# A change to a kernel

A Trainium2 kernel in raw Bass. Each change is traced through the code before it is run; then its result is given, and at the end why.

## The inputs

From the reference program:

~~~python
D_MODEL = 1024
BATCH = 1
SEQ = 512
DEPTH = 1
N_HEADS = 8
HEAD_DIM = 64
N_KV_GROUPS = 2
HEADS_PER_GROUP = N_HEADS // N_KV_GROUPS
ATTN_WIDTH = N_HEADS * HEAD_DIM
KV_WIDTH = N_KV_GROUPS * HEAD_DIM
CMP_BLOCK = 32
CMP_STRIDE = 16
CMP_HIDDEN = 128
SEL_BLOCK = 64
SEL_TOP = 16
WINDOW = 512
Q_CHUNK = 64
FORCE_BONUS = 1.0e4
NEG_INF = -1.0e30
CONV_CH = 512
CONV_WIDTH = 31
FFN_DIM = 2816
FFN_CONV_WIDTH = 3
NORM_EPS = 1e-6
IN_SIZES = (ATTN_WIDTH, KV_WIDTH, KV_WIDTH, KV_WIDTH, KV_WIDTH, KV_WIDTH, KV_WIDTH,
            3 * N_HEADS, 2 * CONV_CH, 2 * D_MODEL)
N_IN = sum(IN_SIZES)
MIX_WIDTH = D_MODEL
ATTN_HEAD_DIM = 64
ATTN_WIDTH_2 = MIX_WIDTH // 2
ATTN_HEADS = ATTN_WIDTH_2 // ATTN_HEAD_DIM
ATTN_KV_HEADS = ATTN_HEADS // 4
ATTN_KV_WIDTH = ATTN_KV_HEADS * ATTN_HEAD_DIM
WINDOW_2 = 128
ATTN_BLOCK = 128
HGRN_KEY_DIM = 128
HGRN_WIDTH = MIX_WIDTH - ATTN_WIDTH_2
HGRN_HEADS = HGRN_WIDTH // HGRN_KEY_DIM
HGRN_VAL_DIM = HGRN_WIDTH // HGRN_HEADS
N_MOD = 6
def setup_inputs(seed=0):
    out = dict(first_inputs(seed))
    for name, value in second_inputs(seed + 1).items():
        if name != "x":
            out[name + "_2"] = value
    return out
def setup_inputs(seed=0):
    import zlib
    import numpy as np
    out = dict(_drawn_inputs(seed))
    spreads = {}
    factors = {'cmp_pe_k': 8.0,
     'cmp_pe_v': 2.763,
     'conv_dw_b': 3.592,
     'conv_ln_g': 2.725,
     'conv_ln_b': 7.485,
     'ffn_dw_b': 3.975,
     'mix_norm_g_2': 4.079,
     'b_in_2': 3.925,
     'attn_sinks_2': 64.0,
     'attn_out_g_2': 23.265,
     'hgrn_lb_logits_2': 8.0,
     'hgrn_out_g_2': 7.863,
     'ffn_norm_g_2': 3.659,
     'conv_b_2': 26.377}
    for name, (base, spread) in spreads.items():
        noise = np.random.default_rng([zlib.crc32(name.encode()), seed]).standard_normal(out[name].shape)
        drawn = base * np.exp(spread * noise) if base else spread * noise
        out[name] = __import__('jax').numpy.asarray(drawn.astype(out[name].dtype))
    for name, factor in factors.items():
        out[name] = (out[name] * factor).astype(out[name].dtype)
    return out
~~~

## The kernel

This version passes the check below. Parts that the changes do not touch are left out, as marked.

~~~python
import numpy as np
import concourse.bass as bass
from concourse import mybir
from contextlib import ExitStack
F32 = mybir.dt.float32
F32R = mybir.dt.float32r
U8 = mybir.dt.uint8
ALU = mybir.AluOpType
ACT = mybir.ActivationFunctionType
AX = mybir.AxisListType
P = 128
D = 1024
T = 512
KD = D // P
QT = T // P
HEADS = 8
DH = 64
PAIRS = HEADS // 2
# ... lines 19 to 23 left out
FFN = 2816
FT = FFN // P
# ... lines 26 to 30 left out
HG = 4
NMOD = 6
LEVELS = [1, 2, 4, 8, 16, 32, 64]
S_CMP, S_Q, S_K, S_V, S_U, S_MERGE = 0, 2, 6, 8, 10, 18
S_ATTN, S_CONV, S_OUT, S_UP, S_DOWN = 34, 42, 50, 58, 102
S_FH, S_QH, S_IH, S_Q2, S_KV2, S_GH = 126, 130, 134, 138, 142, 144
S_OUT2, S_UP2, S_DOWN2, S_END = 148, 156, 200, 224
ADA_EARLY = 6
# ... lines 39 to 41 left out
CHUNKS = [(1, (h,), None) for h in range(HG)]
# ... lines 43 to 72 left out
def evacuations():
    bank, freed = {}, {}
# ... lines 75 to 77 left out
        freed[s] = (who, count[who])
# ... lines 79 to 109 left out
def build(nc, a, out):
    where, n_small = small_rows()
    BANK, FREED = evacuations()
    NSM = (n_small + P - 1) // P
    ctx = ExitStack()
    with ctx:
# ... lines 116 to 125 left out
        def sem(name):
            return nc.alloc_semaphore(name)
        raw = [sb(f"raw{i}", [P, 2048]) for i in range(2)]
        w_hi = [sb(f"w_hi{i}", [P, 8, P], F32R) for i in range(4)]
        w_lo = [sb(f"w_lo{i}", [P, 8, P], F32R) for i in range(4)]
        xT = sb("xT", [P, KD, T])
        h_hi = sb("h_hi", [P, KD, T], F32R)
        h_lo = sb("h_lo", [P, KD, T], F32R)
        ident = sb("ident", [P, P])
        ones = sb("ones", [P, P])
        small = sb("small", [P, NSM, P])
        sm = small[:, :, :].rearrange("p a b -> p (a b)")
        rstd = sb("rstd", [P, T])
        sq = sb("sq", [P, 2, T])
        hn = sb("hn", [P, 2, T])
        mod = sb("mod", [P, NMOD * KD])
        gain2 = sb("gain2", [P, 2, KD])
# ... lines 143 to 146 left out
        eps_t = sb("eps_t", [P, 1])
# ... lines 148 to 226 left out
        ps = [nc.alloc_psum_tensor(f"ps{i}", [P, 512], F32) for i in range(8)]
        raw_in = [sem(f"raw_in{i}") for i in range(2)]
        hi_done, lo_done, tile_done = sem("hi_done"), sem("lo_done"), sem("tile_done")
        freed = {"act": sem("freed_by_act"), "dve": sem("freed_by_dve")}
# ... lines 231 to 233 left out
        misc_loaded = sem("misc_loaded")
        consts = sem("consts")
        x_turned, x_copied = sem("x_turned"), sem("x_copied")
# ... lines 237 to 242 stand in the diff
            sem("hid_done"), sem("hid_copied"), sem("gelu_parts"), sem("gelu_done"))
        cmp_kv_done, cmp_kv_copied = sem("cmp_kv_done"), sem("cmp_kv_copied")
        wg_split_hi, wg_split, gate_done, gate_ready = sem("wg_split_hi"), sem("wg_split"), sem("gate_done"), sem("gate_ready")
# ... lines 246 to 256 left out
        merged, m_hi, m_lo = sem("merged"), sem("m_hi"), sem("m_lo")
# ... lines 258 to 283 left out
        def col(name, i=0, n=1):
            at = where[name][0]
            return sm[:, at + i:at + i + n] if isinstance(i, int) else sm[:, bass.ds(i + at, n)]
# ... lines 287 to 290 left out
        def two_columns(w, cols, u, width=P):
            dst = raw[u % 2][:, :].rearrange("p (k n) -> p k n", k=KD)
# ... lines 293 to 295 left out
        def paired_rows(w, c0, u, nk_dst=PAIRS, more=None):
            dst = raw[u % 2][:, 0:nk_dst * 256].rearrange("p (k n) -> p k n", k=nk_dst)
# ... lines 298 to 354 left out
        DEPTH_OF = {s: (4 if S_ATTN <= s < S_OUT else
                        PARTS[(s - (S_DOWN if s < S_FH else S_DOWN2)) // 2 % 3][1]
                        if S_DOWN <= s < S_FH or s >= S_DOWN2 else KD) for s in range(S_END)}
        def wait_bank(eng, s, shift=0):
            prev = max((t for t in range(s) if BANK[t] == BANK[s] and t in FREED), default=None)
            if prev is not None:
                who, n = FREED[prev]
                eng.wait_ge(freed[who], n + shift)
        def x_ready(eng, norm, k):
# ... lines 364 to 379 stand in the diff
        def small_dmas(eng, which):
            flat = rows[:, :, :]
            def put(name, rows_ap, c0=0, c1=P, n=None):
# ... lines 383 to 474 left out
        def _(sp):
# ... lines 476 to 542 left out
        def _(pool):
# ... lines 544 to 568 left out
            def lo(s, slot=None, count=None):
                pool.wait_ge(hi_done, s + 1 if count is None else count)
                slot = s if slot is None else slot
                nk = 8 if count is not None else DEPTH_OF[s]
                part = raw[slot // 2 % 2][:, 0:nk * 256].rearrange("p (k n) -> p k n", k=nk)
                pool.tensor_tensor(w_lo[slot % 4][:, 0:nk, :], part[:, :, slot % 2 * P:(slot % 2 + 1) * P],
                                   w_hi[slot % 4][:, 0:nk, :].bitcast(F32), ALU.subtract).then_inc(lo_done, 1)
            def norm_lo(norm):
                for k in range(1, KD, 2):
                    pool.wait_ge(n_hi, HN_BASE[norm] + k + 1)
                    pool.tensor_tensor(h_lo[:, k, :], normed_tile(norm, k), h_hi[:, k, :].bitcast(F32),
                                       ALU.subtract).then_inc(n_lo[1], 1)
            for s in range(S_UP + 4):
# ... lines 582 to 588 stand in the diff
            for s in range(S_DOWN, S_Q2):
                lo(s)
                if s == S_FH + 3:
                    norm_lo(3)
# ... lines 593 to 599 stand in the diff
            for s in range(S_DOWN2, S_END):
                lo(s)
        @block.scalar
        def _(act):
# ... lines 604 to 608 left out
            def hi(s):
                if s >= S_END:
                    return
                u = s // 2
                act.wait_ge(raw_in[u % 2], RAW_COUNT[u])
                if s >= 4:
                    act.wait_ge(tile_done, s - 3)
                nk = DEPTH_OF[s]
                part = raw[u % 2][:, 0:nk * 256].rearrange("p (k n) -> p k n", k=nk)
                act.activation(w_hi[s % 4][:, 0:nk, :], part[:, :, s % 2 * P:(s % 2 + 1) * P],
                               ACT.Copy).then_inc(hi_done, 1)
            def evac(s, dst, func=ACT.Copy, src=None, **kw):
                act.wait_ge(tile_done, s + 1)
                act.activation(dst, ps[BANK[s]][:, :] if src is None else src, func, **kw).then_inc(freed["act"], 1)
            def load_sqrt():
                act.activation(scratch[:, :], eps_t[:, :], ACT.Sqrt)
            def square(norm, k):
                x_ready(act, norm, k)
# ... lines 627 to 637 stand in the diff
                    t = normed_tile(norm, k)
                    if shift is None:
                        act.activation(h_hi[:, k, :], t, ACT.Copy).then_inc(n_hi, 1)
                    elif k % 2 == 0:
# ... lines 642 to 648 stand in the diff
            act.dma_start(w2[:, 1, :], a["cmp_v_w2"][0]).then_inc(misc_loaded, 16)
            act.dma_start(sinks[:, 0, :], a["attn_sinks_2"].to_broadcast([P, HEADS])).then_inc(misc_loaded, 16)
            act.dma_start(wg[:, :, :], k_tiles(w_in, 0, KD, 1280, 24)).then_inc(wg_loaded, 16)
            act.wait_ge(consts, 1)
            load_sqrt()
            for k in range(KD):
                square(0, k)
            root(0)
# ... lines 657 to 660 left out
            act.activation(cond[:, :], col("c_2", 0, KD), ACT.Silu).then_inc(cond_ready, 1)
            act.activation(nq_bias[:, :], col("bq", 0, PAIRS), ACT.Copy, scale=-SCALE).then_inc(cond_ready, 1)
# ... lines 663 to 665 left out
            for h in range(HEADS):
                g, i = divmod(h, PAIRS)
                dst = cbias[:, g * 16:(g + 1) * 16, :].rearrange("p (t i) n -> p t i n", i=PAIRS)[:, :, i, :]
# ... lines 669 to 705 left out
            def head_bias(n):
                i, g, _ = ITEMS[n * QT]
# ... lines 708 to 759 left out
            for c in range(CC):
                act.wait_ge(ln_norm, c + 1)
                act.activation(acc[:, c, :], acc[:, c, :], ACT.Silu, scale=col("conv_ln_g", c),
                               bias=col("conv_ln_b", c)).then_inc(cv_ready, 1)
                act.wait_ge(cv_ready, c + 1)
                act.activation(cv_hi[:, c, :], acc[:, c, :], ACT.Copy).then_inc(cv_hi_done, 1)
                hi(S_CONV + c)
            for c in range(2, 4):
                x = mg[:, c * 4:(c + 1) * 4, :]
                act.wait_ge(freed["act"], FREED[S_MERGE + 4 * c + 3][1])
                act.activation(x, x, ACT.Sigmoid).then_inc(gate_sig, 1)
            for s in range(S_CONV, S_OUT):
                hi(s + 4)
# ... lines 773 to 785 stand in the diff
                done0 = FREED[s0][1]
                with act.Fori(0, FT // 2) as i:
                    act.activation(scratch[:, :], eps_t[:, :], ACT.Silu)
                    for j in range(4):
                        half, t = j // 2, j % 2
                        s = s0 + 4 + j
                        u = s // 2
                        act.wait_ge(raw_in[u % 2], i * 16 + RAW_COUNT[u])
                        act.wait_ge(tile_done, i * 4 + (s - 3))
                        part = raw[u % 2][:, :].rearrange("p (k n) -> p k n", k=KD)
                        act.activation(w_hi[s % 4][:, :, :], part[:, :, s % 2 * P:(s % 2 + 1) * P],
                                       ACT.Copy).then_inc(hi_done, 1)
                        if half == 0 or not second:
# ... lines 799 to 801 left out
                            act.activation((ua, uv)[half][:, t, :], ps[BANK[s0 + j]][:, :], ACT.Identity,
                                           scale=col(wname, m + 2 * wide), bias=col(bname, m)).then_inc(biased, 1)
# ... lines 804 to 810 left out
            def act_down(s0, norm):
                for n in range(25):
                    if n >= 5 and n % 6 in (5, 0):
                        k = (n - 5) // 6 * 2 + (n % 6 == 0)
                        square(norm, k)
                        if norm == 2:
# ... lines 817 to 819 left out
                            act.activation(hn[:, k % 2, :], xT[:, k, :], ACT.Square,
                                           scale=col("final_g", k)).then_inc(squared2, 1)
# ... lines 822 to 850 left out
            for j in range(NI + 2):
                if j < NI:
# ... lines 853 to 859 left out
                    act.activation(stat[:, 22 + r:23 + r], stat[:, 18 + r:19 + r], ACT.Exp,
                                   bias=sinks[:, 0, h:h + 1]).then_inc(e2_done, 1)
# ... lines 862 to 869 left out
                if c is not None:
                    heads, _ = CHUNKS[c][1:]
                    act.wait_ge(chunk_done, c + 1)
                    bank = ps[CHUNK_BANK[c % 2]]
                    if CHUNKS[c][0] == 128:
                        dst = off[:, heads[0]:heads[0] + 2, 0:256]
                        src = bank[:, :].rearrange("p (h n) -> p h n", h=2)
                    else:
                        dst, src = off[:, heads[0], 256:768], bank[:, :]
# ... lines 879 to 904 left out
            for i in range(2, PAIRS):
                act.wait_ge(o2_copied, i + 1)
                act.activation(sq[:, i % 2, :], q2T[:, i, :], ACT.Square).then_inc(n2_sq, 1)
            load_sqrt()
            act.wait_ge(n2_sum, PAIRS)
            act.activation(rstd[:, :], ps[7][:, :], ACT.Sqrt, scale=1.0 / CONV_CH, bias=eps_t[:, 0:1]).then_inc(n2_root, 1)
            act.wait_ge(r_inv, 2 * HG)
            act.activation(kd[:, :, :], kd[:, :, :], ACT.Sqrt).then_inc(r_root, 1)
            act.wait_ge(freed["act"], FREED[S_GH + 3][1])
            act.activation(hgo[:, :, :], hgo[:, :, :], ACT.Silu).then_inc(gate2_silu, 1)
            for i in range(PAIRS):
                act.wait_ge(n2_norm, i + 1)
                act.activation(h_hi[:, i, :], q2T[:, i, :], ACT.Copy).then_inc(n2_hi, 1)
# ... lines 918 to 930 stand in the diff
            act.activation(stat[:, 0:QT], ps[7][:, 0:QT], ACT.Sqrt, scale=1.0 / D, bias=eps_t[:, 0:1]).then_inc(y_root, 1)
            act.wait_ge(y_inv, 1)
            act.wait_ge(y_turned, 1)
            for t in range(QT):
                act.activation(y_out[:, t, 0:512], ps[Y_BANK[0][t]][:, :], ACT.Copy,
                               scale=stat[:, QT + t:QT + t + 1]).then_inc(y_copied[0], 1)
        @block.vector
        def _(dve):
# ... lines 939 to 943 left out
            def norm(n, gain, shift=None, first=None):
                dve.wait_ge(rooted, ROOT[n])
                dve.reciprocal(rstd[:, :], rstd[:, :]).then_inc(inverted, 1)
                dve.wait_ge(inverted, ROOT[n])
                if first is not None:
                    first()
                b = HN_BASE[n]
                back = 2 if n == 3 else 4
                for k in range(KD + back // 2):
                    if k < KD:
                        if k >= back:
                            lo_ready(dve, n, k - back)
                        dve.scalar_tensor_tensor(out=normed_tile(n, k), in0=xT[:, k, :], scalar=gain(k), in1=rstd[:, :],
                                                 op0=ALU.mult, op1=ALU.mult).then_inc(normed, 1)
                    m = k - back // 2
                    if m >= 0 and m % 2 == 0:
                        dve.wait_ge(n_hi, b + m + 1)
                        if shift is None:
                            ins = dve.tensor_tensor(h_lo[:, m, :], normed_tile(n, m), h_hi[:, m, :].bitcast(F32),
                                                    ALU.subtract)
                        else:
                            ins = dve.scalar_tensor_tensor(out=h_lo[:, m, :], in0=normed_tile(n, m), scalar=shift(m),
# ... lines 966 to 971 stand in the diff
            def take_small():
                dve.wait_ge(small_turned, 1)
                n = min(512, NSM * P)
# ... lines 975 to 977 left out
            norm(0, lambda k: col("norm1_g", k), first=take_small)
            l0, l1 = col("hgrn_lb_logits_2", 0, HG), col("hgrn_lb_logits_2", HG, HG)
            link(dve.tensor_tensor(lower[:, 2, :], l0, l1, ALU.max))
            dve.tensor_tensor(lower[:, 0, :], l0, lower[:, 2, :], ALU.subtract)
            dve.tensor_tensor(lower[:, 1, :], l1, lower[:, 2, :], ALU.subtract).then_inc(lb_max, 1)
# ... lines 983 to 991 left out
            for n in range(2):
                dve.wait_ge(tile_done, n + 1)
                src = ps[BANK[n]]
# ... lines 995 to 1052 left out
            def tap(n):
                c, m = n % CC, n // CC
                src = z[:, c, m:m + T]
# ... lines 1056 to 1129 left out
            for m in range(KD + 1):
# ... lines 1131 to 1138 left out
                if m:
                    dve.wait_ge(m_hi, m)
                    dve.tensor_tensor(h_lo[:, m - 1, :], mg[:, m - 1, :], h_hi[:, m - 1, :].bitcast(F32),
                                      ALU.subtract).then_inc(m_lo, 1)
            def ada_reduce(n, loaded, i=None):
                buf = n % 2
                count = lambda v: v if i is None else i * 2 + v
                dve.wait_ge(ada_in[buf], loaded)
                dve.tensor_tensor(ada[buf][:, :, :], ada[buf][:, :, :],
                                  cond[:, :].unsqueeze(2).to_broadcast([P, KD, P]), ALU.mult).then_inc(ada_scaled, 1)
                dve.wait_ge(ada_scaled, count(n + 1))
                if n >= 2:
                    dve.wait_ge(ada_done, count(n - 1))
# ... lines 1152 to 1164 stand in the diff
                per = 2 if second else 4
                dve.sem_inc(g_lo_done, 2)
                with dve.Fori(0, FT // 2) as i:
                    for j in range(4):
                        half, t = j // 2, j % 2
                        src = ps[BANK[s0 + j]]
                        if half and second:
                            dve.wait_ge(silu_done, i * 2 + (FT + t + 1))
                            dve.wait_ge(tile_done, i * 4 + (s0 + j + 1))
                            dve.tensor_tensor(uv[:, t, :], src[:, :], ua[:, t, :], ALU.mult).then_inc(freed["dve"], 1)
# ... lines 1175 to 1203 left out
            for n in range(24):
                if n % 6 >= 4:
                    k = n // 6 * 2 + n % 2
                    dve.wait_ge(tile_done, S_DOWN + n + 1)
                    dve.tensor_tensor(xT[:, k, :], ps[BANK[S_DOWN + n]][:, :], xT[:, k, :],
                                      ALU.add).then_inc(freed["dve"], 1)
                m = ADA_EARLY + ADA_UP + n
                if m < NMOD * KD:
                    ada_reduce(m, 16 * (m // 2 + 1))
            dve.wait_ge(ada_done, NMOD * KD)
            link(dve.tensor_tensor(mod[:, :], ps[6][:, 0:NMOD * KD], col("ada_b_2", 0, NMOD * KD), ALU.add))
            for n, (name, c) in enumerate((("mix_norm_g_2", KD), ("ffn_norm_g_2", 4 * KD))):
# ... lines 1216 to 1222 stand in the diff
            dve.scalar_tensor_tensor(out=rstd[:, :], in0=ps[5][:, :], scalar=1.0 / D, in1=sq[:, 0, :],
                                     op0=ALU.mult, op1=ALU.add).then_inc(mean_ready, 1)
            norm(3, lambda k: gain2[:, 0, k:k + 1], lambda k: mod[:, k:k + 1])
            dve.wait_ge(rooted, ROOT[2])
            dve.reciprocal(sq[:, 1, :], sq[:, 1, :]).then_inc(inverted, 1)
            dve.wait_ge(inverted, ROOT[2])
            for k in range(KD):
                dve.scalar_tensor_tensor(out=xT[:, k, :], in0=xT[:, k, :], scalar=col("final_g", k), in1=sq[:, 1, :],
                                         op0=ALU.mult, op1=ALU.mult).then_inc(x2_ready, 1)
            for h in range(HG):
                dve.wait_ge(freed["act"], FREED[S_FH + h][1])
                dve.tensor_scalar(hf[:, h, :], hf[:, h, :], lower[:, 3, h:h + 1], lower[:, 2, h:h + 1],
                                  ALU.mult, ALU.add).then_inc(f_ready, 1)
# ... lines 1236 to 1243 left out
            def scale_queries(n):
# ... lines 1245 to 1247 left out
                dst = qd[n % 2][:, :, :].rearrange("p h t -> p (h t)").rearrange("p (m c) -> p m c", c=b)
# ... lines 1249 to 1270 left out
            def take_scores(c):
# ... lines 1272 to 1279 left out
                else:
                    half = HG * T // (2 * kind) // 2
# ... lines 1282 to 1284 left out
                    dve.copy_predicated(by_tile(pairs_of(hs, kind)[:, m0:m0 + half, 1, :]),
# ... lines 1286 to 1288 left out
            def hgrn_step(c):
                take_scores(c)
                if c + 2 < SUMMED_CHUNKS:
                    multiply(c + 2)
                n = CHUNKS[c][2]
# ... lines 1294 to 1301 stand in the diff
            dve.wait_ge(q_scaled, 1)
            dve.wait_ge(setup2, 1)
            for s in range(S_Q2, S_GH):
# ... lines 1305 to 1308 left out
            for j in range(NI + 2):
                if j < NI:
# ... lines 1311 to 1319 left out
                    link(dve.tensor_tensor_reduce(out=sc2[:, r, 0:L], in0=ps[4 + r][:, 0:L], in1=dist2[:, 2 * P - L:],
                                                  scale=1.0, scalar=3.0e38, op0=ALU.add, op1=ALU.min,
# ... lines 1322 to 1345 left out
            for i in range(PAIRS + 1):
                if i < PAIRS:
                    dve.scalar_tensor_tensor(out=q2T[:, i, :], in0=q2T[:, i, :], scalar=col("attn_out_g_2", i),
                                             in1=rstd[:, :], op0=ALU.mult, op1=ALU.mult).then_inc(n2_norm, 1)
                if i:
                    dve.wait_ge(n2_hi, i)
                    dve.tensor_tensor(h_lo[:, i - 1, :], q2T[:, i - 1, :], h_hi[:, i - 1, :].bitcast(F32),
                                      ALU.subtract).then_inc(n2_lo, 1)
            dve.wait_ge(gate2_silu, 1)
            for hd in range(HG):
                dve.wait_ge(r_scaled, hd + 1)
                dve.scalar_tensor_tensor(out=hq[:, hd, :], in0=hq[:, hd, :], scalar=col("hgrn_out_g_2", hd),
                                         in1=hgo[:, hd, :], op0=ALU.mult, op1=ALU.mult).then_inc(r_norm, 1)
            for hd in range(2, HG):
# ... lines 1360 to 1373 stand in the diff
                dve.wait_ge(squared, SQ_BASE[5] + k + 1)
                if k:
                    if k >= 2:
                        dve.wait_ge(squares_added, k - 1)
                    dve.tensor_tensor(hn[:, 0, :], sq[:, 0, :] if k == 1 else hn[:, 0, :], sq[:, k % 2, :],
                                      ALU.add).then_inc(squares_added, 1)
                dve.wait_ge(freed["dve"], FREED[S_DOWN2 + k // 2 * 6 + 4 + k % 2][1])
                dve.tensor_scalar(xT[:, k, :], xT[:, k, :], col("final_norm_g_2", k), None, ALU.mult).then_inc(y_ready, 1)
            dve.wait_ge(y_root, 1)
            dve.reciprocal(stat[:, QT:2 * QT], stat[:, 0:QT]).then_inc(y_inv, 1)
# ... lines 1384 to 1389 left out
        def _(pe):
            def split_product(out_ap, w, wl, x, xl, first, last):
                pe.matmul(out_ap, w, x, start=first, stop=False)
                pe.matmul(out_ap, w, xl, start=False, stop=False)
                return pe.matmul(out_ap, wl, x, start=False, stop=last)
            def tile(s, x, xl, k0=0, first=True, last=True, part=(0, None), ready=None, signal=True):
                nk = DEPTH_OF[s]
                lo_k, hi_k = part[0], nk if part[1] is None else part[1]
                if lo_k == 0:
                    pe.wait_ge(lo_done, s + 1)
                    if first:
                        wait_bank(pe, s)
                for k in range(lo_k, hi_k):
                    if ready is not None:
                        ready(k0 + k)
                    ins = split_product(ps[BANK[s]][:, :], w_hi[s % 4][:, k, :], w_lo[s % 4][:, k, :],
# ... lines 1406 to 1411 stand in the diff
            def norm_sum(n, k):
                pe.wait_ge(squared, SQ_BASE[n] + k + 1)
                pe.matmul(ps[7][:, :], ones[:, :], sq[:, k % 2, :], start=k == 0, stop=k == KD - 1).then_inc(summed, 1)
                if n == 2:
                    pe.wait_ge(squared2, k + 1)
                    pe.matmul(ps[5][:, :], ones[:, :], hn[:, k % 2, :], start=k == 0, stop=k == KD - 1).then_inc(summed2, 1)
            def parts(sem, base=0):
                return lambda k: pe.wait_ge(sem, base + k + 1)
            def normed_parts(norm):
# ... lines 1421 to 1548 left out
            tile(S_ATTN, att_hi, att_lo, ready=parts(att_lo_done))
            for c in range(CC):
                pe.wait_ge(ln_sq, c + 1)
                pe.matmul(ps[5][:, :], ones[:, :], sq[:, c % 2, :], start=c == 0, stop=c == CC - 1).then_inc(ln_sqsum, 1)
            for s in range(S_ATTN + 1, S_CONV):
                tile(s, att_hi, att_lo)
            for s in range(S_CONV, S_OUT):
                tile(s, cv_hi, cv_lo, ready=parts(cv_lo_done) if s == S_CONV else None)
            def ada_tile(n, buf, count):
# ... lines 1558 to 1588 stand in the diff
                for t in ts:
                    for k in ks:
                        ins = pe.transpose(ps[Y_BANK[half][t]][:, k % 4 * P:(k % 4 + 1) * P], xT[:, k, t * P:(t + 1) * P],
                                           ident[:, :])
                    if ks[-1] % 4 == 3:
                        if half or t == QT - 1:
                            ins.then_inc(y_turned, 1)
            def down(s0, second):
                norm = 5 if second else 2
                for n in range(24):
# ... lines 1599 to 1605 left out
                    tile(s, g_hi, g_lo, k0, first=n // 2 % 3 == 0, last=n // 2 % 3 == 2,
                         ready=parts(g_lo_done, second * (FT + 2) + 2) if n in (0, 2, 4) else None)
# ... lines 1608 to 1674 left out
            for j in range(NI + 2):
# ... lines 1676 to 1720 left out
                if hd is not None:
# ... lines 1722 to 1724 left out
                    pe.matmul(ps[R_BANK][:, :], ones[:, :], sq[:, hd % 2, :], start=True, stop=True).then_inc(r_sum, 1)
            pe.wait_ge(av_copied, HG)
            for i in range(PAIRS):
                pe.wait_ge(n2_sq, i + 1)
# ... lines 1729 to 1741 stand in the diff
                ins = pe.matmul(ps[7][:, t:t + 1], hn[:, 0, t * P:(t + 1) * P], ones[:, 0:1], start=True, stop=True)
            ins.then_inc(y_sum, 1)
            turn_output(1, range(4, KD), range(QT - 1))
            pe.wait_ge(y_root, 1)
            turn_output(1, range(4, KD), range(QT - 1, QT))
INPUTS = ["x", "norm1_g", "w_in", "cmp_pe_k", "cmp_pe_v", "cmp_k_w1", "cmp_k_w2", "cmp_v_w1", "cmp_v_w2",
          "w_attn_br", "conv_dw_w", "conv_dw_b", "conv_ln_g", "conv_ln_b", "w_conv_br", "w_out", "norm2_g",
# ... lines 1749 to 1763 left out
~~~

## The check

Each version is built for the chip and then run in the instruction-level simulator with its race detector on. The run must end, and the outputs must be finite and agree with the reference within bounds. A version can fail by a data race, a semaphore race, a deadlock, NaN or inf, wrong values, a read of memory that it has not written, or a refusal by the build. The simulator fills memory that was never written with NaN and refuses most reads of bytes that still belong to an earlier tile. The race detector takes semaphore waits and drains, with what follows from them, as order. Queue order serves between TensorE's matmuls and transposes, except in the row-tile case below; on another engine it does not order a compute instruction's write after an earlier compute instruction's read, whatever the distance. It also counts as data races, when nothing orders them, two engines on one PSUM bank and 32-partition quadrant, reads included; two matmuls from different row tiles of one tiling mode into one bank and quadrant; and two Pool instructions in which different Q7 cores both read or both write the same 16 partitions, the cores being counted from each operand's start partition. A wait on an engine's compute instruction covers its earlier compute instructions. Most reads of SBUF or PSUM bytes last written under another tensor's name are refused, padding included.

## Change 1, to the kernel above

~~~diff
--- before.py
+++ after.py
@@ -237,6 +237,7 @@
         small_turned, small_ready = sem("small_turned"), sem("small_ready")
         squared, summed, rooted, inverted = sem("squared"), sem("summed"), sem("rooted"), sem("inverted")
         normed, n_hi = sem("normed"), sem("n_hi")
+        half_done, x_half, half_added, half_lo = sem("half_done"), sem("x_half"), sem("half_added"), sem("half_lo")
         n_lo = [sem("n_lo_even"), sem("n_lo_odd")]
         squared2, summed2, mean_ready, shifted = sem("squared2"), sem("summed2"), sem("mean_ready"), sem("shifted")
         hid_done, hid_copied, gelu_parts, gelu_done = (
@@ -364,16 +365,27 @@
             if norm == 0:
                 eng.wait_ge(x_copied, k + 1)
             else:
-                s = {1: S_OUT + k, 4: S_OUT2 + k,
-                     2: S_DOWN + k // 2 * 6 + 4 + k % 2, 5: S_DOWN2 + k // 2 * 6 + 4 + k % 2}[norm]
+                s = {2: S_DOWN + k // 2 * 6 + 4 + k % 2, 5: S_DOWN2 + k // 2 * 6 + 4 + k % 2}[norm]
                 eng.wait_ge(freed["dve"], FREED[s][1])
-        SQ_BASE = {0: 0, 1: 8, 2: 16, 4: 24, 5: 32}
-        HN_BASE = {0: 0, 1: 8, 3: 16, 4: 24}
-        ROOT = {0: 1, 1: 2, 3: 3, 2: 4, 4: 5, 5: 6}
+        HALF = T // 2
+        COLS = [slice(0, HALF), slice(HALF, T)]
+        SPLIT_FROM = [S_OUT, S_OUT2]
+        SQUARES, PIECES = 12, 2 * KD
+        SQ_BASE, HALF_SQ = {0: 0, 2: KD + SQUARES, 5: 2 * KD + 2 * SQUARES}, [KD, 2 * KD + SQUARES]
+        SUM_BASE, HALF_SUM = {0: 0, 2: KD + 2}, [KD, 2 * KD + 2]
+        HN_BASE, HALF_HN = {0: 0, 3: KD + PIECES}, [KD, 2 * KD + PIECES]
+        LO_BASE = {0: 0, 3: KD}
+        ROOT, HALF_ROOT = {0: 1, 3: 4, 2: 5}, [1, 5]
+        def square_of(q):
+            k = q if q < KD else q - 4
+            cols = slice(0, T) if q < 4 else COLS[q // KD]
+            return k, cols, rstd[:, :] if q == 0 else (hn, sq)[k // 2 % 2][:, k % 2, cols]
+        def piece_of(p):
+            return p % KD, COLS[p // KD], ps[4 + p % 2][:, COLS[p // KD]]
         def normed_tile(norm, k):
             return hn[:, k % 2, :] if norm == 3 else (hn, sq)[k // 2 % 2][:, k % 2, :]
         def lo_ready(eng, norm, k):
-            eng.wait_ge(n_lo[k % 2], (HN_BASE[norm] + k) // 2 + 1)
+            eng.wait_ge(n_lo[k % 2], (LO_BASE[norm] + k) // 2 + 1)
         ITEMS = [(i, g, t) for i in range(PAIRS) for g in range(2) for t in range(QT)]
         NI = len(ITEMS)
         FIRST_KEYS = [max(0, t - 1) for t in range(QT)]
@@ -582,7 +594,6 @@
                 lo(s)
                 if s == 1:
                     norm_lo(0)
-            norm_lo(1)
             with pool.Fori(0, FT // 2 - 1) as i:
                 for j in range(4):
                     lo(None, S_UP + j, i * 4 + (S_UP + j + 5))
@@ -593,7 +604,6 @@
                 if s >= S_FH + 4:
                     tables2(pool, link, s - S_FH - 4)
             hgrn_pool(pool, lo)
-            norm_lo(4)
             with pool.Fori(0, FT // 2 - 1) as i:
                 for j in range(4):
                     lo(None, S_UP2 + j, i * 4 + (S_UP2 + j + 5))
@@ -627,11 +637,60 @@
                 if k >= 2 and norm == 5:
                     act.wait_ge(squares_added, k - 1)
                 elif k >= 2:
-                    act.wait_ge(summed, SQ_BASE[norm] + k - 1)
+                    act.wait_ge(summed, SUM_BASE[norm] + k - 1)
                 act.activation(sq[:, k % 2, :], xT[:, k, :], ACT.Square).then_inc(squared, 1)
             def root(norm):
-                act.wait_ge(summed, SQ_BASE[norm] + KD)
+                act.wait_ge(summed, SUM_BASE[norm] + KD)
                 act.activation(rstd[:, :], ps[7][:, :], ACT.Sqrt, scale=1.0 / D, bias=eps_t[:, 0:1]).then_inc(rooted, 1)
+            def half_square(b, q):
+                k, cols, dst = square_of(q)
+                if 4 <= q < KD:
+                    act.wait_ge(x_half, 4 * b + q - 3)
+                else:
+                    act.wait_ge(freed["dve"], FREED[SPLIT_FROM[b] + k][1])
+                if 5 <= q < KD:
+                    act.wait_ge(half_added, (KD - 1) * b + q - 4)
+                act.activation(dst, xT[:, k, cols], ACT.Square).then_inc(squared, 1)
+            def half_root(b, half):
+                act.wait_ge(summed, HALF_SUM[b] + half + 1)
+                act.activation(ps[7][:, COLS[half]], ps[7][:, COLS[half]], ACT.Sqrt, scale=1.0 / D,
+                               bias=eps_t[:, 0:1]).then_inc(rooted, 1)
+            def half_piece_hi(b, n, shift):
+                k, cols, src = piece_of(n)
+                act.wait_ge(normed, HALF_HN[b] + n + 1)
+                if shift is None:
+                    act.activation(h_hi[:, k, cols], src, ACT.Copy).then_inc(n_hi, 1)
+                else:
+                    act.activation(h_hi[:, k, cols], src, ACT.Identity, bias=shift(k)).then_inc(n_hi, 1)
+            def split_norm_act(b, s_next, shift=None):
+                s0 = SPLIT_FROM[b]
+                for q in range(4):
+                    if q == 3:
+                        load_sqrt()
+                    hi(s0 + q + 4)
+                    half_square(b, q)
+                for q in range(4, KD):
+                    half_square(b, q)
+                half_root(b, 0)
+                hi(s_next)
+                half_square(b, 8)
+                half_piece_hi(b, 0, shift)
+                half_piece_hi(b, 1, shift)
+                hi(s_next + 1)
+                half_piece_hi(b, 2, shift)
+                half_square(b, 9)
+                half_piece_hi(b, 3, shift)
+                half_piece_hi(b, 4, shift)
+                hi(s_next + 2)
+                half_piece_hi(b, 5, shift)
+                half_square(b, 10)
+                half_piece_hi(b, 6, shift)
+                half_piece_hi(b, 7, shift)
+                hi(s_next + 3)
+                half_square(b, 11)
+                half_root(b, 1)
+                for n in range(KD, PIECES):
+                    half_piece_hi(b, n, shift)
             def norm_hi(norm, shift=None):
                 for k in range(KD):
                     act.wait_ge(normed, HN_BASE[norm] + k + 1)
@@ -642,7 +701,7 @@
                         act.activation(h_hi[:, k, :], t, ACT.Identity, bias=shift(k)).then_inc(n_hi, 1)
                     else:
                         act.activation(t, t, ACT.Identity, bias=shift(k)).then_inc(shifted, 1)
-                        act.wait_ge(shifted, (HN_BASE[norm] - HN_BASE[3] + k) // 2 + 1)
+                        act.wait_ge(shifted, k // 2 + 1)
                         act.activation(h_hi[:, k, :], t, ACT.Copy).then_inc(n_hi, 1)
             small_dmas(act, 0)
             act.dma_start(w2[:, 0, :], a["cmp_k_w2"][0]).then_inc(misc_loaded, 16)
@@ -773,13 +832,7 @@
                 m = s - S_CONV
                 act.wait_ge(merged, m + 1)
                 act.activation(h_hi[:, m, :], mg[:, m, :], ACT.Copy).then_inc(m_hi, 1)
-            for k in range(KD):
-                if k == KD - 1:
-                    load_sqrt()
-                hi(S_OUT + k + 4)
-                square(1, k)
-            root(1)
-            norm_hi(1)
+            split_norm_act(0, S_UP)
             def ffn_act(s0, second):
                 wname, bname = ("conv_w_2", "conv_b_2") if second else ("ffn_dw_w", "ffn_dw_b")
                 wide = FT if second else 2 * FT
@@ -918,13 +971,7 @@
             for hd in range(HG):
                 act.wait_ge(r_norm, hd + 1)
                 act.activation(h_hi[:, PAIRS + hd, :], hq[:, hd, :], ACT.Copy).then_inc(r_hi, 1)
-            for k in range(KD):
-                if k == KD - 1:
-                    load_sqrt()
-                hi(S_OUT2 + k + 4)
-                square(4, k)
-            root(4)
-            norm_hi(4, lambda k: mod[:, 3 * KD + k:3 * KD + k + 1])
+            split_norm_act(1, S_UP2, lambda k: mod[:, 3 * KD + k:3 * KD + k + 1])
             ffn_act(S_UP2, 1)
             act_down(S_DOWN2, 5)
             act.wait_ge(y_sum, 1)
@@ -966,6 +1013,77 @@
                                                            in1=h_hi[:, m, :].bitcast(F32), op0=ALU.add,
                                                            op1=ALU.subtract)
                         ins.then_inc(n_lo[0], 1)
+            def half_add(b, q):
+                _, cols, src = square_of(q)
+                dve.wait_ge(squared, HALF_SQ[b] + q + 1)
+                if q > 1:
+                    dve.wait_ge(half_added, (KD - 1) * b + q - 1)
+                dve.tensor_tensor(rstd[:, cols], src, rstd[:, cols], ALU.add).then_inc(half_added, 1)
+            def half_invert(b, half):
+                dve.wait_ge(rooted, HALF_ROOT[b] + half + 1)
+                dve.reciprocal(ps[7][:, COLS[half]], ps[7][:, COLS[half]]).then_inc(inverted, 1)
+                dve.wait_ge(inverted, HALF_ROOT[b] + half + 1)
+            def half_piece(b, n, gain):
+                k, cols, dst = piece_of(n)
+                if n >= 2:
+                    dve.wait_ge(half_lo, PIECES * b + n - 1)
+                dve.scalar_tensor_tensor(out=dst, in0=xT[:, k, cols], scalar=gain(k), in1=ps[7][:, cols],
+                                         op0=ALU.mult, op1=ALU.mult).then_inc(normed, 1)
+            def half_piece_lo(b, n, shift):
+                k, cols, src = piece_of(n)
+                dve.wait_ge(n_hi, HALF_HN[b] + n + 1)
+                hi_part = h_hi[:, k, cols].bitcast(F32)
+                if shift is None:
+                    ins = dve.tensor_tensor(h_lo[:, k, cols], src, hi_part, ALU.subtract)
+                else:
+                    ins = dve.scalar_tensor_tensor(out=h_lo[:, k, cols], in0=src, scalar=shift(k), in1=hi_part,
+                                                   op0=ALU.add, op1=ALU.subtract)
+                ins.then_inc(half_lo, 1)
+            def split_norm(b, residual, gain, shift=None, between=lambda k: None):
+                s0 = SPLIT_FROM[b]
+                def whole(k):
+                    dve.wait_ge(tile_done, s0 + k + 1)
+                    residual(k, slice(0, T)).then_inc(freed["dve"], 1)
+                def first_half(k):
+                    dve.wait_ge(half_done, 4 * b + k - 3)
+                    residual(k, COLS[0]).then_inc(x_half, 1)
+                def second_half(k):
+                    dve.wait_ge(tile_done, s0 + k + 1)
+                    residual(k, COLS[1]).then_inc(freed["dve"], 1)
+                def two_pieces(n):
+                    half_piece(b, n, gain)
+                    half_piece_lo(b, n - 1, shift)
+                    half_piece(b, n + 1, gain)
+                    half_piece_lo(b, n, shift)
+                for k in range(4):
+                    whole(k)
+                    between(k)
+                    if k:
+                        half_add(b, k)
+                for k in range(4, KD):
+                    first_half(k)
+                    between(k)
+                    if k > 4:
+                        half_add(b, k - 1)
+                half_add(b, KD - 1)
+                second_half(4)
+                half_invert(b, 0)
+                half_piece(b, 0, gain)
+                two_pieces(1)
+                second_half(5)
+                two_pieces(3)
+                two_pieces(5)
+                second_half(6)
+                half_piece(b, 7, gain)
+                half_piece_lo(b, 6, shift)
+                half_piece_lo(b, 7, shift)
+                second_half(7)
+                half_invert(b, 1)
+                half_piece(b, KD, gain)
+                for n in range(KD + 1, PIECES):
+                    half_piece(b, n, gain)
+                    half_piece_lo(b, n - 1, shift)
+                half_piece_lo(b, PIECES - 1, shift)
             for k in range(KD):
                 dve.wait_ge(x_turned, k + 1)
                 dve.tensor_copy(xT[:, k, :], ps[k % (KD - 1)][:, :]).then_inc(x_copied, 1)
@@ -1152,13 +1270,10 @@
                 dve.tensor_reduce(ada_sum[buf][:, :], ada[buf][:, :, :].rearrange("p k n -> p n k"), AX.X,
                                   ALU.add).then_inc(ada_summed, 1)
             dve.wait_ge(cond_ready, 1)
-            for k in range(KD):
-                s = S_OUT + k
-                dve.wait_ge(tile_done, s + 1)
-                dve.tensor_tensor(xT[:, k, :], ps[BANK[s]][:, :], xT[:, k, :], ALU.add).then_inc(freed["dve"], 1)
-                if k < ADA_EARLY:
-                    ada_reduce(k, 16 * (k // 2 + 1))
-            norm(1, lambda k: col("norm2_g", k))
+            ada_reduce(0, 16)
+            split_norm(0, lambda k, cols: dve.tensor_tensor(xT[:, k, cols], ps[BANK[S_OUT + k]][:, cols], xT[:, k, cols], ALU.add),
+                       lambda k: col("norm2_g", k),
+                       between=lambda k: ada_reduce(k + 1, 16 * ((k + 1) // 2 + 1)) if k + 1 < ADA_EARLY else None)
             def ffn_dve(s0, second):
                 wname = "conv_w_2" if second else "ffn_dw_w"
                 wide = FT if second else 2 * FT
@@ -1216,7 +1331,7 @@
                 link(dve.tensor_scalar(gain2[:, n, :], mod[:, c:c + KD], 1.0, None, ALU.add))
                 link(dve.tensor_tensor(gain2[:, n, :], gain2[:, n, :], col(name, 0, KD), ALU.mult))
             link(dve.tensor_tensor(gain2[:, 0, :], gain2[:, 0, :], col("final_g", 0, KD), ALU.mult))
-            dve.wait_ge(summed, SQ_BASE[2] + KD)
+            dve.wait_ge(summed, SUM_BASE[2] + KD)
             dve.tensor_scalar(sq[:, 0, :], ps[7][:, :], EPS / D, EPS * EPS, ALU.mult, ALU.add).then_inc(mean_ready, 1)
             dve.wait_ge(summed2, KD)
             dve.wait_ge(mean_ready, 1)
@@ -1294,8 +1409,8 @@
                 if n is not None and n != CHUNKS[c - 1][2] and n + 1 < len(ALL):
                     merge_decays(n)
                     scale_queries(n + 1)
-            dve.wait_ge(n_lo[0], (HN_BASE[3] + KD) // 2)
-            dve.wait_ge(n_lo[1], (HN_BASE[3] + KD) // 2)
+            dve.wait_ge(n_lo[0], (LO_BASE[3] + KD) // 2)
+            dve.wait_ge(n_lo[1], (LO_BASE[3] + KD) // 2)
             multiply(0)
             multiply(1)
             scale_queries(0)
@@ -1360,14 +1475,16 @@
                 dve.wait_ge(r_hi, hd + 1)
                 dve.tensor_tensor(h_lo[:, PAIRS + hd, :], hq[:, hd, :], h_hi[:, PAIRS + hd, :].bitcast(F32),
                                   ALU.subtract).then_inc(r_lo[1], 1)
+            def gated(s, k, gate, cols):
+                return dve.scalar_tensor_tensor(out=xT[:, k, cols], in0=ps[BANK[s]][:, cols],
+                                                scalar=mod[:, gate * KD + k:gate * KD + k + 1],
+                                                in1=xT[:, k, cols], op0=ALU.mult, op1=ALU.add)
             def gated_residual(s, k, gate):
                 dve.wait_ge(tile_done, s + 1)
-                dve.scalar_tensor_tensor(out=xT[:, k, :], in0=ps[BANK[s]][:, :], scalar=mod[:, gate * KD + k:gate * KD + k + 1],
-                                         in1=xT[:, k, :], op0=ALU.mult, op1=ALU.add).then_inc(freed["dve"], 1)
+                gated(s, k, gate, slice(0, T)).then_inc(freed["dve"], 1)
             dve.wait_ge(x2_ready, KD)
-            for k in range(KD):
-                gated_residual(S_OUT2 + k, k, 2)
-            norm(4, lambda k: gain2[:, 1, k:k + 1], lambda k: mod[:, 3 * KD + k:3 * KD + k + 1])
+            split_norm(1, lambda k, cols: gated(S_OUT2 + k, k, 2, cols), lambda k: gain2[:, 1, k:k + 1],
+                       lambda k: mod[:, 3 * KD + k:3 * KD + k + 1])
             ffn_dve(S_UP2, 1)
             for k in range(KD):
                 gated_residual(S_DOWN2 + k // 2 * 6 + 4 + k % 2, k, 5)
@@ -1406,6 +1523,41 @@
                                         x[:, k0 + k, :], xl[:, k0 + k, :], first and k == 0, last and k == nk - 1)
                 if hi_k == nk and signal:
                     ins.then_inc(tile_done, 1)
+            def half_tile(s, half, x, xl, ready=None, read=None):
+                if half == 0:
+                    pe.wait_ge(lo_done, s + 1)
+                    wait_bank(pe, s)
+                elif read is not None:
+                    pe.wait_ge(x_half, read)
+                cols = COLS[half]
+                for k in range(KD):
+                    if ready is not None:
+                        ready(k)
+                    ins = split_product(ps[BANK[s]][:, cols], w_hi[s % 4][:, k, :], w_lo[s % 4][:, k, :],
+                                        x[:, k, cols], xl[:, k, cols], k == 0, k == KD - 1)
+                ins.then_inc((half_done, tile_done)[half], 1)
+            def first_sum(b):
+                pe.wait_ge(half_added, (KD - 1) * (b + 1))
+                pe.matmul(ps[7][:, COLS[0]], ones[:, :], rstd[:, COLS[0]], start=True, stop=True).then_inc(summed, 1)
+            def second_sum(b):
+                pe.wait_ge(normed, HALF_HN[b] + KD)
+                pe.matmul(ps[7][:, COLS[1]], ones[:, :], rstd[:, COLS[1]], start=True, stop=False)
+                for q in range(KD, SQUARES):
+                    pe.wait_ge(squared, HALF_SQ[b] + q + 1)
+                    ins = pe.matmul(ps[7][:, COLS[1]], ones[:, :], square_of(q)[2], start=False, stop=q == SQUARES - 1)
+                ins.then_inc(summed, 1)
+            def into_split_norm(b, ready, after=lambda n: None):
+                s0 = SPLIT_FROM[b]
+                for n in range(4):
+                    tile(s0 + n, h_hi, h_lo, ready=ready if n == 0 else None)
+                    after(n)
+                for n in range(4, KD):
+                    half_tile(s0 + n, 0, h_hi, h_lo)
+                    after(n)
+                for n in range(4, KD):
+                    half_tile(s0 + n, 1, h_hi, h_lo, read=4 * b + n - 3)
+                    if n == 4:
+                        first_sum(b)
             def keep_warm(bank, n):
                 for _ in range(n):
                     pe.matmul(ps[bank][:, 0:P], ones[:, :], ident[:, :], start=True, stop=True)
@@ -1558,31 +1710,34 @@
                 pe.wait_ge(ada_summed, count)
                 pe.matmul(ps[6][:, bass.ds(n, 1)] if not isinstance(n, int) else ps[6][:, n:n + 1],
                           ada_sum[buf][:, :], ones[:, 0:1], start=True, stop=True).then_inc(ada_done, 1)
-            for s in range(S_OUT, S_UP):
-                tile(s, h_hi, h_lo, ready=parts(m_lo) if s == S_OUT else None)
-                if s > S_OUT:
-                    norm_sum(1, s - S_OUT - 1)
-                n = s - S_OUT - 2
-                if 0 <= n < ADA_EARLY - 1:
+            def early_ada(tile_n):
+                n = {1: 0, 2: 1, 3: 2, 5: 3, 6: 4}.get(tile_n)
+                if n is not None:
                     ada_tile(n, n % 2, n + 1)
-            norm_sum(1, KD - 1)
-            keep_warm(4, 22)
-            def ffn_pe(s0, norm):
-                with pe.Fori(0, FT // 2) as i:
+            into_split_norm(0, parts(m_lo), early_ada)
+            def ffn_pe(s0, b):
+                for half in range(2):
                     for j in range(4):
-                        s = s0 + j
+                        half_tile(s0 + j, half, h_hi, h_lo,
+                                  ready=(lambda k: pe.wait_ge(half_lo, PIECES * b + KD * half + k + 1)) if j == 0 else None)
+                        if (half, j) == (0, 1):
+                            second_sum(b)
+                        if half and j % 2 and b == 0:
+                            n = ADA_EARLY - 1 + j // 2
+                            ada_tile(n, n % 2, n + 1)
+                with pe.Fori(0, FT // 2 - 1) as i:
+                    for j in range(4):
+                        s = s0 + 4 + j
                         pe.wait_ge(lo_done, i * 4 + (s + 1))
                         pe.wait_ge(freed["dve"], i * 4 + (FREED[s][1] - 4))
                         for k in range(KD):
-                            if j == 0:
-                                lo_ready(pe, norm, k)
                             ins = split_product(ps[BANK[s]][:, :], w_hi[s % 4][:, k, :], w_lo[s % 4][:, k, :],
                                                 h_hi[:, k, :], h_lo[:, k, :], k == 0, k == KD - 1)
                         ins.then_inc(tile_done, 1)
-                        if norm == 1 and j % 2:
-                            n = ADA_EARLY - 1 + j // 2
+                        if b == 0 and j % 2:
+                            n = ADA_EARLY + 1 + j // 2
                             ada_tile(i * 2 + n, n % 2, i * 2 + (n + 1))
-            ffn_pe(S_UP, 1)
+            ffn_pe(S_UP, 0)
             def turn_output(half, ks, ts):
                 for k in ks:
                     pe.wait_ge(y_ready, k + 1)
@@ -1729,13 +1884,8 @@
                 pe.matmul(ps[7][:, :], ones[:, :], (hn, sq)[i // 2][:, i % 2, :], start=i == 0, stop=i == PAIRS - 1).then_inc(n2_sum, 1)
             keep_warm(4, 24)
             mixed_parts = lambda k: pe.wait_ge(n2_lo, k + 1) if k < PAIRS else pe.wait_ge(r_lo[k // 2 % 2], k % 2 + 1)
-            for s in range(S_OUT2, S_UP2):
-                tile(s, h_hi, h_lo, ready=mixed_parts if s == S_OUT2 else None)
-                if s > S_OUT2:
-                    norm_sum(4, s - S_OUT2 - 1)
-            norm_sum(4, KD - 1)
-            keep_warm(4, 22)
-            ffn_pe(S_UP2, 4)
+            into_split_norm(1, mixed_parts)
+            ffn_pe(S_UP2, 1)
             down(S_DOWN2, 1)
             pe.wait_ge(squares_added, KD - 1)
             for t in range(QT):
~~~

### Trace

1. Hunks in order.
- Semaphores: adds `half_done`, `x_half`, `half_added`, `half_lo`.
- Tables: new count bases; `square_of`, `piece_of` (banks 4 and 5); `lo_ready` uses `LO_BASE`.
- Pool: removes `norm_lo(1)` and `norm_lo(4)`.
- ACT: adds `half_square`, `half_root`, `half_piece_hi`, `split_norm_act`, replacing two square/root/norm_hi blocks (`rstd`, `hn`, `sq`, `h_hi`, `ps[7]`).
- DVE: adds `half_add`, `half_invert`, `half_piece`, `half_piece_lo`, `split_norm`; moves early `ada_reduce`; `gated` splits columns.
- PE: adds `half_tile`, `first_sum`, `second_sum`, `into_split_norm`; peels one FFN trip; moves early `ada_tile`; drops two `keep_warm` calls.

2. Do the counts agree?
- `squared`: norm 0 ends at 8, block 0 at 20 (`SQ_BASE[2]`=20), norm 2 at 28 (`HALF_SQ[1]`=28), block 1 at 40 (`SQ_BASE[5]`=40).
- `summed`: 8, 10, 18; `SUM_BASE[2]`=10, `HALF_SUM[1]`=18.
- `rooted` and `inverted`: 1; 2 and 3; norm 3 at 4; norm 2 at 5; 6 and 7. `HALF_ROOT` [1, 5] fits.
- `normed` and `n_hi`: 8, 24, 32; `HN_BASE[3]`=24, `HALF_HN[1]`=32.
- `n_lo`: four each from norm 0, so `LO_BASE[3]`=8 gives 5 for k=0. `shifted` is now used by norm 3 alone, so `k // 2 + 1` is right.

`SUM_BASE` has no key 5, but `square(5, k)` takes the `squares_added` branch, and the final root is a separate `y_root` activation.

3. Squares. q=0 goes to `rstd`; q=1 to `hn[:,1]`; 2 and 3 to `sq[:,0]`, `sq[:,1]`; 4 to `hn[:,0,0:256]`; 5 to `hn[:,1]`, and so on. Can q=5 overwrite q=1 early? It waits `half_added >= 7b+1`, which is `half_add(1)`, the reader of q=1. q=6 and q=7 wait 2 and 3, covering readers of 2 and 3. q=8 writes the untouched second columns of `hn[:,0]`. q=9 waits for `freed["dve"]` from `second_half(5)`, issued after every add; the wait covers earlier DVE instructions. Older PE reads of these buffers are covered because each `freed` follows a `tile_done`.

4. Sums. `half_add(1..3)` adds all columns, q=4..7 only the first half. `rstd[:,0:256]` therefore holds eight squares and `rstd[:,256:512]` four; `second_sum` adds q=8..11. Each in-place add with q>1 waits on the previous one, and `half_add(1)` waits `squared` for q=0 and q=1. Values are right.

5. Half tiles. PE writes `S_OUT+4` columns 0:256, increments `half_done`; DVE `first_half(4)` waits `half_done >= 1`. Could the second half collide with that read in one bank? `pe.wait_ge(x_half, read)` with read=4·0+4−3=1 stops PE until the read completes; n=7 waits 4, and block 1 waits 5 to 8. The second half's `start=True` clears bits across the bank. By the Trainium skill's PSUM page only bits are cleared and data stays; the first half's group is already complete, so nothing still accumulates there. This closes.

6. `ps[7]`. `first_sum` writes columns 0:256, ACT roots them in place, DVE inverts, pieces 0 to 7 read them. Does `second_sum` write this bank while DVE reads it? It waits `normed >= HALF_HN[b] + KD`, that is all eight pieces finished. DVE's next access is `half_invert(b, 1)`, behind `rooted`, which follows the second `summed`. Ordered.

7. Pieces in banks 4 and 5. Piece 2 rewrites bank 4: it waits `half_lo >= 1`, so `half_piece_lo(0)` ended, and that waited ACT's `n_hi` for piece 0. ACT reading piece 1 is in bank 5. Piece 3 waits 2, piece 8 waits 7, piece 15 waits 14. Thus DVE and ACT are never in one of these banks together. Each vector instruction has just one PSUM tensor input (`ps[7]` or the piece), with an fp32 PSUM or F32R SBUF output; the PSUM page's one-input limit is kept.

Do main tiles use banks 4 or 5? `evacuations` is left out. On ACT and DVE the FFN code indexes only `BANK[s0+j]` for four j, while `ps[5]`, `ps[6]`, `ps[7]` serve separate sums and the removed `keep_warm(4, 22)` treated bank 4 as spare. This supports banks outside the pieces but does not print them.

8. Does ACT overwrite `h_hi` that S_OUT still needs? Pieces 0 to 7 write only columns 0:256, and start after `first_sum`, which PE issues after every whole tile and every first half. MATMULs complete in program order by the TensorE page, so those reads are finished; remaining second halves read columns 256:512. Pieces 8 to 15 come after `second_sum`, issued after all S_OUT tiles. The same chain covers DVE's `h_lo` writes.

9. Deadlock in the norm.
- PE runs `half_tile(4, 1)` after `x_half` 1, then `first_sum` waits seven adds. Those need squares 4..7, which need `x_half` 1..4; DVE gives them after first halves already issued.
- ACT then takes `half_root(0)`, `hi(S_UP)` (tile_done S_UP−3, second half of tile 4), and q=8 after `second_half(4)`, which DVE issues before `half_invert(0)`.
- q=9 needs `second_half(5)`, behind `two_pieces(1)`, which needs n_hi for 0 and 1, already issued.
- q=10 needs `second_half(6)`, behind `half_piece_lo(5)`; ACT issued piece 5 just before.
- q=11 needs `second_half(7)`, behind low parts 6 and 7; ACT issued both.

No cycle appears.

10. PE in the FFN. `half_tile(S_UP, 0)` waits `half_lo` up to 16b+8, then `second_sum` comes after j=1 and waits q=11, available above. Tiles j=2 and 3 need banks freed by `second_half(6)` and `(7)`, already before `half_invert(1)`. Their weights come from `hi(S_UP+2)` and `hi(S_UP+3)`, both before q=11. Half 1 waits to 16b+16. `tile_done` increments once per tile, so weight slots stay held for both halves. The loop is ten trips of s0+4+j; i=0, j=0 waits `FREED[s0+4][1]-4`, the old trip 1 count; i=9 reaches s0+43.

11. Early modulation. `ada_reduce(2)` waits ada_done 1: `ada_tile(0)` follows tile 1 and needs only reduce 0. Reduce 4 waits 3: tile 3's `ada_tile(2)` needs reduce 2. Reduce 5 waits 4: `ada_tile(3)` follows `half_tile(5, 0)`, needing reduce 3. Columns 5 and 6 follow half 1; the loop begins at 7 with buffer 1, parity preserved. No cycle.

12. Removed Pool work. Its `n_lo` increments have gone together with the `lo_ready` waits in `ffn_pe`, replaced by `half_lo`. Weight `hi` calls still run S_OUT+4 to S_UP+3 in order.

13. The riskiest access is PE writing second columns of a bank whose first columns DVE reads; `pe.wait_ge(x_half, read)` closes it, as `normed` closes `ps[7]`. The remaining uncertainty is the unprinted bank map. No fault was found, so the forecast is a pass.

Verdict before the run: it passes the check (chance of passing: 85 in 100).

### Result

The version failed with a data race.

~~~text
PsumBankConflict: PSUM bank conflict (core 0): DVE READ(ps0) and the earlier PE WRITE(ps0) both use PSUM bank 0, partitions 0-31, and nothing orders them: the earlier instruction is PE instruction #4810 and engine DVE is only synchronized with PE instructions through #4786.
Prior Instruction I-9841 :  PE Matmult out=[dt.float32@ps0_set:[[512, 128], [1, 256]]] in=[dt.float32r@h_hi_60_set+3584:[[4096, 128], [1, 256]], dt.float32r@w_lo0_55_set+896:[[1024, 128], [1, 128]]] start_tensor_calc=False stop_tensor_calc=True tile_size=(128, 128) tile_position=(0, 0)  update:S[half_done]++1
Current Instruction I-4678 : DVE TensorScalarPtr wait:S[half_done]>=5 out=[dt.float32@xT_59_set+2048:[[4096, 128], [1, 256]]] in=[dt.float32@ps0_set:[[512, 128], [1, 256]], dt.float32@mod_68_set+20:[[48, 128], [1, 1]], dt.float32@xT_59_set+2048:[[4096, 128], [1, 256]]] op0=AluOpType.mult reverse0=False op1=AluOpType.add reverse1=False apply_transpose=False is_tensor_scalar_addr=False is_scalar_tensor_tensor=True is_tensor_tensor_scan=False negate_second_output=False  update:S[x_half]++1
~~~

## Trying a fix

The message pairs PE #4810, the last matmul of a first half in `ps0`, with DVE's read of that half into `xT` at offset 2048, which is k=4. DVE is ordered with PE only through #4786, 24 matmuls earlier, or one product tile of eight times three. The added wait `half_done >= 4 * b + k - 3` asks for 5 in block 1. In block 0, `into_split_norm` raises `half_done` to 4, but the four `half_tile(s0 + j, 0, ...)` calls in `ffn_pe(S_UP, 0)` raise it to 8. So 5 to 8 are stale for k=4 to 7, and block 1's first halves are counts 9 to 12. The wait needs a base of 8 per block. Correcting that one line covers all four k; `x_half`, `half_added` and `half_lo` advance by 4, 7 and 16, as their bases say.

~~~diff
--- before.py
+++ after.py
@@ -1046,5 +1046,5 @@
                     residual(k, slice(0, T)).then_inc(freed["dve"], 1)
                 def first_half(k):
-                    dve.wait_ge(half_done, 4 * b + k - 3)
+                    dve.wait_ge(half_done, 8 * b + k - 3)
                     residual(k, COLS[0]).then_inc(x_half, 1)
                 def second_half(k):
~~~

Block 0 keeps its waits of 1 to 4. Block 1 now waits for 9 to 12, which only its own first halves supply, and PE issues all four before it needs `x_half`, so no cycle arises. The FFN's extra increments follow the counted ones on PE, so they do not race with the waits. The remaining risk is a fault later in block 1 or its FFN that this one hid, or a bank use in a left-out line; the other printed counts agree. Chance of passing: 88 in 100.

The patched version passed the check.

The run confirms that the base of 8 removes the reported conflict and that no second fault stood behind it in the check; the patched version was not run on a chip. The patch cures the fault: block 1's read now waits for its own first halves. It adds no other order and gives up no part of the change. The literal 8 ties the wait to the four unneeded increments of `half_done` in each `ffn_pe` call.

## Why change 1 failed

The deciding rule is that two engines on one PSUM bank and quadrant need an order between them. The Trainium skill's PSUM page says that a TensorE write against a VectorE read there raises `PSUM_COLLISION`, and that the read mostly gets wrong data. The read could also take an incomplete sum. A chip run could be harmed.

Before the change, `gated_residual` read each whole tile behind `dve.wait_ge(tile_done, s + 1)`. `tile_done` rises once per tile and the wait counts tiles over the whole kernel, so nothing raised elsewhere could meet it early.

The trace in hindsight. Step 2 went wrong by omission: under "Do the counts agree?" it tallied `squared`, `summed`, `rooted`, `inverted`, `normed`, `n_hi` and `n_lo`, but not the new `half_done`. Step 5 then traced `half_done >= 1` for block 0 only. Its "block 1 waits 5 to 8" described `x_half`, which does get four increments per block; block 1's waits on `half_done` were not checked.

Step 10 walked through `half_tile(S_UP, 0)` and counted `tile_done` "once per tile", but never asked what the half 0 call increments. The printed `(half_done, tile_done)[half]` beside `for half in range(2)` in `ffn_pe` answers that.

Step 13's closing line, `pe.wait_ge(x_half, read)`, orders the second half after DVE's read; it does not hold that read behind the first half. That needs `half_done`, so "No fault was found" does not stand.

To carry over. When a helper that increments a semaphore has more than one caller, total its increments over all callers and compare with the bases of the later waits, here `4 * b + k - 3` for the second block.
